# Final output-projection units, final RMSNorm and the y store split by column halves, with explicit activation-table preloads

A Trainium2 kernel in raw Bass, reviewed for correctness before it was run.

## The reference

~~~python
import math
import jax, jax.numpy as jnp
from jax import lax
import numpy as np
D_MODEL = 1024
BATCH = 1
SEQ = 512
DEPTH = 2
DEC_BATCH = 8
DEC_SEQ = 8
PAST_LEN = 4096
PAGE_SIZE = 128
EXPAND = 2
D_MIX = EXPAND * D_MODEL
D_SSD = D_MIX // 2
D_RET = D_MIX // 4
D_POOL = D_MIX // 4
SSD_HEAD_DIM = 64
SSD_HEADS = D_SSD // SSD_HEAD_DIM
SSD_GROUPS = 2
SSD_HPG = SSD_HEADS // SSD_GROUPS
SSD_STATE = 128
CONV_WIDTH = 4
CONV_DIM = D_SSD + 2 * SSD_GROUPS * SSD_STATE
SSD_CHUNK = 128
RET_HEADS = 8
RET_HEAD_DIM = D_RET // RET_HEADS
RET_CHUNK = 128
ROPE_BASE = 10000.0
POOL_WINDOWS = (2, 4, 8, 16)
POOL_GROUPS = len(POOL_WINDOWS)
POOL_GROUP_DIM = D_POOL // POOL_GROUPS
POOL_BUF = max(POOL_WINDOWS) - 1
EPS = 1e-6
IN_SIZES = (D_SSD, CONV_DIM, SSD_HEADS, D_RET, D_RET, D_RET, D_RET, D_POOL, D_POOL)
D_IN_PROJ = sum(IN_SIZES)
kernel_name = "hymba_style_ssd_retention_pool_decoder_step"
def rmsnorm(x, w):
    xf = x.astype(jnp.float32)
    y = xf * lax.rsqrt(jnp.mean(xf * xf, axis=-1, keepdims=True) + EPS)
    return (y * w.astype(jnp.float32)).astype(x.dtype)
def split_cols(a, sizes):
    idx = np.cumsum(np.array(sizes))[:-1].tolist()
    return jnp.split(a, idx, axis=-1)
def to_chunks(a, c):
    b, l = a.shape[:2]
    return jnp.moveaxis(a.reshape(b, l // c, c, *a.shape[2:]), 1, 0)
def from_chunks(a):
    a = jnp.moveaxis(a, 0, 1)
    return a.reshape(a.shape[0], -1, *a.shape[3:])
def causal_conv(xbc, buf, w, b):
    ext = jnp.concatenate([buf.astype(xbc.dtype), xbc], axis=1)
    l = xbc.shape[1]
    y = ext[:, 0:l] * w[0]
    for t in range(1, CONV_WIDTH):
        y = y + ext[:, t:t + l] * w[t]
    return jax.nn.silu(y + b), ext[:, -(CONV_WIDTH - 1):]
def ssd_chunked(x, dt, a, bm, cm, h0):
    l = x.shape[1]
    c = math.gcd(l, SSD_CHUNK)
    causal = jnp.tril(jnp.ones((c, c), dtype=bool))[None, :, :, None, None]
    def step(h, inp):
        xc, dtc, bc, cc = inp
        cum = jnp.cumsum(dtc * a, axis=1)
        seg = cum[:, :, None] - cum[:, None, :]
        decay = jnp.exp(jnp.where(causal, seg, -jnp.inf))
        xdt = xc * dtc[..., None]
        scores = jnp.einsum('btgn,bsgn->btsg', cc, bc)
        y = jnp.einsum('btsg,btsgh,bsghp->btghp', scores, decay, xdt)
        y = y + jnp.einsum('btgn,bghpn->btghp', cc, h) * jnp.exp(cum)[..., None]
        last = cum[:, -1]
        w_end = jnp.exp(last[:, None] - cum)
        h_new = h * jnp.exp(last)[..., None, None] + jnp.einsum('bsgn,bsgh,bsghp->bghpn', bc, w_end, xdt)
        return h_new, y
    h_t, ys = lax.scan(step, h0, (to_chunks(x, c), to_chunks(dt, c), to_chunks(bm, c), to_chunks(cm, c)))
    return from_chunks(ys), h_t
def rotary(x, pos):
    half = x.shape[-1] // 2
    inv = ROPE_BASE ** (-jnp.arange(half, dtype=jnp.float32) / half)
    ang = pos.astype(jnp.float32)[:, None] * inv[None, :]
    cos = jnp.cos(ang)[None, :, None, :]
    sin = jnp.sin(ang)[None, :, None, :]
    x1, x2 = x[..., :half], x[..., half:]
    return jnp.concatenate([x1 * cos - x2 * sin, x1 * sin + x2 * cos], axis=-1)
def retention_chunked(q, k, v, s0):
    l = q.shape[1]
    c = math.gcd(l, RET_CHUNK)
    lg = jnp.log1p(-jnp.exp2(-5.0 - jnp.arange(RET_HEADS, dtype=jnp.float32)))
    idx = jnp.arange(c, dtype=jnp.float32)
    rel = idx[:, None] - idx[None, :]
    dmask = jnp.where(rel[None] >= 0, jnp.exp(jnp.maximum(rel, 0.0)[None] * lg[:, None, None]), 0.0)
    inner_decay = jnp.exp((idx + 1.0)[:, None] * lg[None, :])
    end_decay = jnp.exp((c - 1.0 - idx)[:, None] * lg[None, :])
    chunk_decay = jnp.exp(c * lg)
    def step(s, inp):
        qc, kc, vc = inp
        scores = jnp.einsum('bthd,bshd->bhts', qc, kc) * dmask[None]
        y = jnp.einsum('bhts,bshe->bthe', scores, vc)
        y = y + jnp.einsum('bthd,bhde->bthe', qc, s) * inner_decay[None, :, :, None]
        s_new = s * chunk_decay[None, :, None, None] + jnp.einsum('bshd,sh,bshe->bhde', kc, end_decay, vc)
        return s_new, y
    s_t, ys = lax.scan(step, s0, (to_chunks(q, c), to_chunks(k, c), to_chunks(v, c)))
    return from_chunks(ys), s_t
def multiscale_pool(u, buf, start_pos, pool_w, pool_scale):
    bsz, l, _ = u.shape
    ext = jnp.concatenate([buf.astype(jnp.float32), u.astype(jnp.float32)], axis=1)
    cs = jnp.concatenate([jnp.zeros((bsz, 1, D_POOL), jnp.float32), jnp.cumsum(ext, axis=1)], axis=1)
    pos = start_pos + jnp.arange(l)
    outs = []
    for g, w in enumerate(POOL_WINDOWS):
        sl = slice(g * POOL_GROUP_DIM, (g + 1) * POOL_GROUP_DIM)
        win = cs[:, POOL_BUF + 1:POOL_BUF + 1 + l, sl] - cs[:, POOL_BUF + 1 - w:POOL_BUF + 1 - w + l, sl]
        cnt = jnp.minimum(pos + 1, w).astype(jnp.float32)[None, :, None]
        outs.append(win / cnt - ext[:, POOL_BUF:, sl])
    pooled = jnp.concatenate(outs, axis=-1).reshape(bsz, l, POOL_GROUPS, POOL_GROUP_DIM)
    mixed = jnp.einsum('blgc,gcd->blgd', pooled, pool_w.astype(jnp.float32)).reshape(bsz, l, D_POOL)
    return mixed * pool_scale.astype(jnp.float32), ext[:, -POOL_BUF:]
def mixer_layer(x, ssm_h, conv_buf, ret_s, pool_buf, start_pos, norm_w, w_in, conv_w, conv_b,
                dt_bias, a_log, d_skip, ssd_norm_w, ret_norm_w, pool_w, pool_scale, w_out):
    f32 = jnp.float32
    bsz, l, _ = x.shape
    h = rmsnorm(x, norm_w)
    proj = jnp.einsum('bld,de->ble', h, w_in)
    z, xbc, dt_raw, q, k, v, g_ret, u, g_pool = split_cols(proj, IN_SIZES)
    xbc, conv_new = causal_conv(xbc, conv_buf, conv_w, conv_b)
    xbc = xbc.astype(f32)
    xs = xbc[..., :D_SSD].reshape(bsz, l, SSD_GROUPS, SSD_HPG, SSD_HEAD_DIM)
    bm = xbc[..., D_SSD:D_SSD + SSD_GROUPS * SSD_STATE].reshape(bsz, l, SSD_GROUPS, SSD_STATE)
    cm = xbc[..., D_SSD + SSD_GROUPS * SSD_STATE:].reshape(bsz, l, SSD_GROUPS, SSD_STATE)
    dt = jax.nn.softplus(dt_raw.astype(f32) + dt_bias.astype(f32)).reshape(bsz, l, SSD_GROUPS, SSD_HPG)
    a = -jnp.exp(a_log.astype(f32)).reshape(SSD_GROUPS, SSD_HPG)
    h0 = ssm_h.astype(f32).reshape(bsz, SSD_GROUPS, SSD_HPG, SSD_HEAD_DIM, SSD_STATE)
    y, h_new = ssd_chunked(xs, dt, a, bm, cm, h0)
    y = y + xs * d_skip.astype(f32).reshape(SSD_GROUPS, SSD_HPG, 1)
    gw = SSD_HPG * SSD_HEAD_DIM
    y = y.reshape(bsz, l, SSD_GROUPS, gw) * jax.nn.silu(z.astype(f32)).reshape(bsz, l, SSD_GROUPS, gw)
    y_ssd = rmsnorm(y, ssd_norm_w.reshape(SSD_GROUPS, gw)).reshape(bsz, l, D_SSD)
    pos = start_pos + jnp.arange(l)
    qr = rotary(q.astype(f32).reshape(bsz, l, RET_HEADS, RET_HEAD_DIM), pos)
    kr = rotary(k.astype(f32).reshape(bsz, l, RET_HEADS, RET_HEAD_DIM), pos) * (RET_HEAD_DIM ** -0.5)
    vr = v.astype(f32).reshape(bsz, l, RET_HEADS, RET_HEAD_DIM)
    o, s_new = retention_chunked(qr, kr, vr, ret_s.astype(f32))
    y_ret = rmsnorm(o, ret_norm_w.reshape(RET_HEADS, RET_HEAD_DIM)).reshape(bsz, l, D_RET) * jax.nn.silu(g_ret.astype(f32))
    pm, pool_new = multiscale_pool(u, pool_buf, start_pos, pool_w, pool_scale)
    y_pool = pm * jax.nn.silu(g_pool.astype(f32))
    mix = jnp.concatenate([y_ssd.astype(f32), y_ret.astype(f32), y_pool], axis=-1).astype(x.dtype)
    x = x + jnp.einsum('ble,ed->bld', mix, w_out)
    return (x,
            h_new.reshape(bsz, SSD_HEADS, SSD_HEAD_DIM, SSD_STATE).astype(x.dtype),
            conv_new.astype(x.dtype),
            s_new.astype(x.dtype),
            pool_new.astype(x.dtype))
def setup_inputs(seed: int = 0) -> dict:
    key = jax.random.key(seed)
    ks = jax.random.split(key, 20)
    f32 = jnp.float32
    nrm = lambda k, s: jax.random.normal(k, s, f32)
    x_prompt = nrm(ks[0], (BATCH, SEQ, D_MODEL))
    x_sample = nrm(ks[1], (DEC_BATCH, DEC_SEQ, D_MODEL))
    state_ssm = 0.1 * nrm(ks[2], (DEPTH, DEC_BATCH, SSD_HEADS, SSD_HEAD_DIM, SSD_STATE))
    state_conv = nrm(ks[3], (DEPTH, DEC_BATCH, CONV_WIDTH - 1, CONV_DIM))
    state_ret = 0.1 * nrm(ks[4], (DEPTH, DEC_BATCH, RET_HEADS, RET_HEAD_DIM, RET_HEAD_DIM))
    state_pool = nrm(ks[5], (DEPTH, DEC_BATCH, POOL_BUF, D_POOL))
    norm_w = 1.0 + 0.02 * nrm(ks[6], (DEPTH, D_MODEL))
    w_in = nrm(ks[7], (DEPTH, D_MODEL, D_IN_PROJ)) * D_MODEL ** -0.5
    conv_w = nrm(ks[8], (DEPTH, CONV_WIDTH, CONV_DIM)) * CONV_WIDTH ** -0.5
    conv_b = 0.02 * nrm(ks[9], (DEPTH, CONV_DIM))
    dt0 = jnp.exp(jax.random.uniform(ks[10], (DEPTH, SSD_HEADS), f32, math.log(1e-3), math.log(1e-1)))
    dt_bias = dt0 + jnp.log(-jnp.expm1(-dt0))
    a_log = jnp.log(jax.random.uniform(ks[11], (DEPTH, SSD_HEADS), f32, 1.0, 16.0))
    d_skip = 1.0 + 0.1 * nrm(ks[12], (DEPTH, SSD_HEADS))
    ssd_norm_w = 1.0 + 0.02 * nrm(ks[13], (DEPTH, D_SSD))
    ret_norm_w = 1.0 + 0.02 * nrm(ks[14], (DEPTH, D_RET))
    pool_w = nrm(ks[15], (DEPTH, POOL_GROUPS, POOL_GROUP_DIM, POOL_GROUP_DIM)) * POOL_GROUP_DIM ** -0.5
    pool_scale = 1.0 + 0.1 * nrm(ks[16], (DEPTH, D_POOL))
    w_out = nrm(ks[17], (DEPTH, D_MIX, D_MODEL)) * D_MIX ** -0.5
    final_norm_w = 1.0 + 0.02 * nrm(ks[18], (D_MODEL,))
    return {"x_prompt": x_prompt, "x_sample": x_sample,
            "state_ssm": state_ssm, "state_conv": state_conv, "state_ret": state_ret, "state_pool": state_pool,
            "norm_w": norm_w, "w_in": w_in, "conv_w": conv_w, "conv_b": conv_b,
            "dt_bias": dt_bias, "a_log": a_log, "d_skip": d_skip,
            "ssd_norm_w": ssd_norm_w, "ret_norm_w": ret_norm_w,
            "pool_w": pool_w, "pool_scale": pool_scale, "w_out": w_out, "final_norm_w": final_norm_w}
def reference(x_prompt, x_sample, state_ssm, state_conv, state_ret, state_pool,
              norm_w, w_in, conv_w, conv_b, dt_bias, a_log, d_skip,
              ssd_norm_w, ret_norm_w, pool_w, pool_scale, w_out, final_norm_w):
    dtp = x_prompt.dtype
    zero_ssm = jnp.zeros((BATCH, SSD_HEADS, SSD_HEAD_DIM, SSD_STATE), dtp)
    zero_conv = jnp.zeros((BATCH, CONV_WIDTH - 1, CONV_DIM), dtp)
    zero_ret = jnp.zeros((BATCH, RET_HEADS, RET_HEAD_DIM, RET_HEAD_DIM), dtp)
    zero_pool = jnp.zeros((BATCH, POOL_BUF, D_POOL), dtp)
    yp, ys = x_prompt, x_sample
    p_ssm, p_conv, p_ret, p_pool = [], [], [], []
    s_ssm, s_conv, s_ret, s_pool = [], [], [], []
    for i in range(DEPTH):
        lp = (norm_w[i], w_in[i], conv_w[i], conv_b[i], dt_bias[i], a_log[i], d_skip[i],
              ssd_norm_w[i], ret_norm_w[i], pool_w[i], pool_scale[i], w_out[i])
        yp, a1, a2, a3, a4 = mixer_layer(yp, zero_ssm, zero_conv, zero_ret, zero_pool, 0, *lp)
        ys, b1, b2, b3, b4 = mixer_layer(ys, state_ssm[i], state_conv[i], state_ret[i], state_pool[i], PAST_LEN, *lp)
        p_ssm.append(a1); p_conv.append(a2); p_ret.append(a3); p_pool.append(a4)
        s_ssm.append(b1); s_conv.append(b2); s_ret.append(b3); s_pool.append(b4)
    y_prompt = rmsnorm(yp, final_norm_w)
    y_sample = rmsnorm(ys, final_norm_w)
    return (y_prompt, y_sample,
            jnp.stack(p_ssm), jnp.stack(p_conv), jnp.stack(p_ret), jnp.stack(p_pool),
            jnp.stack(s_ssm), jnp.stack(s_conv), jnp.stack(s_ret), jnp.stack(s_pool))
_drawn_inputs = setup_inputs
def setup_inputs(seed=0):
    import zlib
    import numpy as np
    out = dict(_drawn_inputs(seed))
    spreads = {}
    factors = {'ssd_norm_w': 3.532, 'ret_norm_w': 22.563, 'final_norm_w': 8.461, 'pool_scale': 5.128}
    for name, (base, spread) in spreads.items():
        noise = np.random.default_rng([zlib.crc32(name.encode()), seed]).standard_normal(out[name].shape)
        drawn = base * np.exp(spread * noise) if base else spread * noise
        out[name] = __import__('jax').numpy.asarray(drawn.astype(out[name].dtype))
    for name, factor in factors.items():
        out[name] = (out[name] * factor).astype(out[name].dtype)
    return out
~~~

## The kernel before

This version passed the check below.

Parts that the change does not touch are left out, as marked.

~~~python
from contextlib import ExitStack
import numpy as np
import concourse.bass as bass
from concourse import mybir
F32 = mybir.dt.float32
F32R = mybir.dt.float32r
ALU = mybir.AluOpType
ACT = mybir.ActivationFunctionType
P = 128
DEPTH = 2
D_MODEL = 1024
SEQ = 512
NB, NT = 8, 8
SMP = NB * NT
TOK = SEQ + SMP
HALF = TOK // 2
KT = D_MODEL // P
HEADS = 16
HD = 64
PAIRS = HEADS // 2
GROUPS = 2
CH = 128
TILES = SEQ // CH + 1
RH = 8
RP = RH // 2
CW = 4
CONV_CHUNKS = 12
WINDOWS = (2, 4, 8, 16)
PB = 15
PAST = 4096
EPS = 1e-6
U_DT = 0
U_Q = 1
U_K = U_Q + RP
U_V = U_K + RP
U_CONV = U_V + RP
U_POOL = U_CONV + CONV_CHUNKS
U_GRET = U_POOL + 4
U_GPOOL = U_GRET + RP
U_Z = U_GPOOL + 4
U_OUT = U_Z + PAIRS
LAG = 2
EARLY = 4
OUT_CHUNKS = D_MODEL // P
UNITS = U_OUT + 2 * OUT_CHUNKS
CONV_ORDER = (8, 9, 10, 11, 0, 1, 2, 3, 4, 5, 6, 7)
RAW = 2
STRIPS = 4
def seq_of(q, i):
    return 4 * (i % 2) + 2 * (i // 2) + q
RET_SEQ_OF = [n // 2 + NB // 2 * (n % 2) for n in range(NB)]
SEQ_OF = [seq_of(q, i) for q in range(2) for i in range(STRIPS)]
S_STK = U_CONV - 1
S_RET = U_CONV
S_RST = S_RET + 2 * TILES
S_SSD = S_RST + NB // 2
S_SST = S_SSD + 2 * TILES
S_GATE = S_SST + NB // 2
S_RN = S_GATE - 1
S_PL = S_RN + 1
S_RL = S_GATE + 2
S_NORM = U_OUT
POOL_SLOTS = (U_POOL, U_POOL + 1, S_SSD + 2, S_SSD + 4)
assert S_SST == U_GPOOL + 4 and S_RL + 1 < U_OUT and S_SST >= U_Z and S_GATE + PAIRS // 2 <= U_OUT
HALO = 3 + SEQ + NB * (3 + NT)
CVO = HALO - 3
PHALO = PB + SEQ + NB * (PB + NT)
V_NW, V_CW, V_CB = 0, 8, 8 + 48
V_DS = V_CB + 12
V_SN = V_DS + 8
V_RN = V_SN + 8
V_PS = V_RN + 4
V_N = V_PS + 4
# ... lines 74 to 82 left out
TAB, TAB_N = table_places()
# ... lines 84 to 102 left out
def trunk(nc: bass.Bass, a):
    with ExitStack() as ctx:
# ... lines 105 to 116 left out
        def sem(name, per_layer=0):
            s = ctx.enter_context(nc.semaphore(name))
# ... lines 119 to 189 left out
        acc = ctx.enter_context(nc.psum_tensor("acc", [P, 2, 2, 512], F32))
        mb = ctx.enter_context(nc.psum_tensor("misc", [P, 4, 512], F32))
# ... lines 192 to 194 left out
        ident, blk = T("ident"), T("blk")
        def acc_of(unit):
            return acc[:, unit % 2, :, 0:HALF]
        def halves(ap):
            return ap.rearrange("p (a n) -> p a n", a=2)
        def cols(t):
# ... lines 201 to 289 left out
        b_rstd = sem("branch_rstd", RP + GROUPS)
        b_ln = sem("branch_norm_sum_read", RP + GROUPS)
        b_used = sem("branch_rstd_used", RP)
        y_full = sem("ssd_out_full", KT)
        y_hi = sem("ssd_out_high", KT)
        y_lo = sem("ssd_out_split", KT)
        states_out = sem("small_states_stored", 32)
        x_out = sem("x_stored", 64)
        x_back = [sem(f"x_reloaded_{i}", 16) for i in range(4)]
        ret_free = sem("ret_work_free", 1)
        ssd_free = sem("ssd_work_free", 1)
        halo_saved = sem("halo_saved", 16)
        pool_out = sem("pool_gated", 4)
        ret_full = sem("ret_gated", RP)
        eps_ok = sem("eps_set")
        f_out = sem("y_stored")
        f_ok = sem("y_ready")
        chain_v, chain_a, chain_p = sem("vector_order"), sem("scalar_order"), sem("pool_order")
        def whole(l, u):
            return l * UNITS + u
        def raw_h(part, j):
            return mix[:, j // 4, part, j % 4, :]
        block = ctx.enter_context(nc.Block())
        @block.sync
        def _(sp):
            l = 0
            of = counted(lambda: l)
            def load(unit):
                sp.dma_start(w_raw[:, unit % RAW, :, :], a["w"][unit]).then_inc(s_raw[unit % RAW], 16)
            def spread(t):
                done = cum_in[t % 2]
# ... lines 321 to 332 left out
            def beside(l, s):
# ... lines 334 to 369 left out
                if S_SSD <= s < S_SST and (s - S_SSD) % 2 == 1:
# ... lines 371 to 373 left out
                    if t == TILES - 2:
                        sp.wait_ge(*of(s_h, TILES - 1))
                        sp.dma_start(a["ssm_p"][l], hT[:, :]).then_inc(hp_out, 16)
                        sp.wait_ge(*of(s_Y, TILES - 1))
# ... lines 378 to 398 left out
            def keep(i):
                sp.wait_ge(*of(x_new, OUT_CHUNKS + 2 * i + 2, 0))
                sp.dma_start(a["x_kept"][:, 2 * i:2 * i + 2, :], x[:, 2 * i:2 * i + 2, :]).then_inc(x_out, 16)
            sp.dma_start(vec[:, :], a["vec"][0]).then_inc(vec_in, 16)
# ... lines 403 to 407 left out
            for l in range(DEPTH):
# ... lines 409 to 413 left out
                sp.dma_start(pw[:, :, :], a["pw"][l]).then_inc(s_par, 16)
                for u in range(UNITS):
                    unit = whole(l, u)
                    if unit >= RAW:
                        sp.wait_ge(*of(w_split, unit - RAW + 1, 0))
                        load(unit)
                    if u >= 4:
                        beside(l, u - 4)
                    if l + 1 < DEPTH and u == U_OUT + 10:
                        sp.wait_ge(*of(y_full, KT))
                        sp.dma_start(vec[:, :], a["vec"][l + 1]).then_inc(vec_in, 16)
                    if l + 1 < DEPTH and u == UNITS - 2:
                        keep(0)
                    if l and u in (0, 2, 4):
                        keep(1 + u // 2)
            for i in range(4):
                sp.wait_ge(f_ok, 2 * i + 2)
                sp.dma_start(a["y"][:, 2 * i:2 * i + 2, :], x[:, 2 * i:2 * i + 2, :]).then_inc(f_out, 16)
            sp.wait_ge(f_out, 16 * 4)
        @block.tensor
        def _(pe):
            l = 0
            of = counted(lambda: l)
            def operands(u, k, c):
                if u < EARLY:
                    return raw_h(0, k)[:, c], raw_h(1, k)[:, c]
                if U_OUT <= u < U_OUT + OUT_CHUNKS:
                    return mix[:, k // 4, 0, k % 4, c], mix[:, k // 4, 1, k % 4, c]
                return hin[:, 0, k, c], hin[:, 1, k, c]
            def products(u, half, k):
                unit = whole(l, u)
                out = acc_of(unit)[:, half, :]
                hi, lo = operands(u, k, slice(half * HALF, (half + 1) * HALF))
                wh, wl = w_hi[:, unit % 2, k, :], w_lo[:, unit % 2, k, :]
                pe.matmul(out, wh, hi, start=k == 0, stop=False)
                pe.matmul(out, wh, lo, start=False, stop=False)
                return pe.matmul(out, wl, hi, start=False, stop=k == KT - 1)
            def project_first():
                for step in range(KT + LAG):
                    if step == KT:
                        norm_sum(0)
                    for u, k in ((0, step), (1, step - LAG)):
                        if not 0 <= k < KT:
                            continue
                        if u == 0:
                            pe.wait_ge(*of(p_lo, k + 1))
                        if k == 0:
                            pe.wait_ge(*of(w_split, u + 1))
                        for half in range(2):
                            mm = products(u, half, k)
                        if k == KT - 1:
                            mm.then_inc(proj, 1)
            def project_again():
                pe.wait_ge(*of(w_split, 1))
                pe.wait_ge(*of(x_new, 2 * OUT_CHUNKS - 1, l - 1))
                for k in range(KT):
                    if k == KT // 2:
                        norm_sum(l)
                    pe.wait_ge(*of(p_lo, k + 1))
                    for half in range(2):
                        mm = products(0, half, k)
                mm.then_inc(proj, 1)
            def project(u, between=None):
                pe.wait_ge(*of(w_split, u + 1))
                o = u - U_OUT
                if u == 1:
                    pe.wait_ge(*of(x_new, 2 * OUT_CHUNKS, l - 1))
                elif o < 2:
                    pe.wait_ge(*of(evac, u - 1))
                else:
                    pe.wait_ge(*of(x_new, o - 1))
                for half in range(2):
                    for k in range(KT):
# ... lines 487 to 495 left out
                mm.then_inc(proj, 1)
            def norm_sum(at):
                last = tmp[:, (KT - 1) % 2, :]
                pe.wait_ge(*of(sq_add, KT - 1, at))
                for half in range(2):
                    pe.matmul(mb[:, 2 + half, 0:HALF], ones, halves(ssq[:, :])[:, half, :], start=True, stop=False)
# ... lines 502 to 505 left out
            def ssd_turn(t):
# ... lines 507 to 510 left out
                else:
                    pe.wait_ge(*of(s_h, t))
                    pe.wait_ge(*of(s_y, t))
                for j in range(PAIRS):
# ... lines 515 to 629 left out
            def ret_sums(q):
# ... lines 631 to 636 left out
                for j in range(RP):
                    for e in range(2):
                        r = slice(e * HD, (e + 1) * HD)
                        c = slice(j * P + e * HD, j * P + (e + 1) * HD)
                        for i in range(STRIPS):
                            mm = pe.matmul(mb[r, i, j * HD:(j + 1) * HD], kwm[2 * q + i // 2][strip(i % 2), c],
                                           vtok[strip(i % 2), c], start=True, stop=True)
                mm.then_inc(rs_S, 1)
            def ret_norm_sum(i):
# ... lines 646 to 648 left out
                if i >= 2:
                    pe.wait_ge(*of(b_ln, i - 1))
                for half in range(2):
                    mm = pe.matmul(mb[:, 2 * (i % 2) + half, 0:HALF], blk, halves(ret_sq[i])[:, half, :],
                                   start=True, stop=True)
                mm.then_inc(b_sum, 1)
            def ssd_norm_sum(g):
                pe.wait_ge(*of(b_add, 4 * (g + 1)))
                pe.wait_ge(*of(b_ln, RP))
                for half in range(2):
                    mm = pe.matmul(mb[:, 2 * g + half, 0:HALF], ones, halves(z_gate[g])[:, half, :],
                                   start=True, stop=True)
                mm.then_inc(b_sum, 1)
            def pool_mm_(g):
                pe.wait_ge(*of(pooled_ok, g + 1))
                pe.wait_ge(*of(evac, U_GPOOL + g + 1))
                dst = acc_of(whole(l, U_GPOOL + g))
                for half in range(2):
                    mm = pe.matmul(dst[:, half, :], pw[:, g, :], halves(vT[:, g, :])[:, half, :],
                                   start=True, stop=True)
                mm.then_inc(pool_mm, 1)
            for l in range(DEPTH):
                if l == 0:
                    project_first()
                else:
                    project_again()
                for u in range(1, UNITS):
                    if U_GPOOL + 2 <= u < U_GPOOL + 6:
                        pe.wait_ge(*of(pool_out, u - U_GPOOL - 1))
                    if u == S_RST:
                        project(u, ret_inter)
                    elif S_RST < u <= S_RST + 2:
                        project(u, lambda: ret_sums(u - S_RST - 1))
                    elif u == S_SST:
                        def beside():
                            pool_mm_(3)
                            ssd_inter(0)
                        project(u, beside)
                    elif u == S_SST + 1:
                        project(u, lambda: ssd_inter(1))
                        ssd_inter_turn()
                    elif S_SST + 2 <= u < S_SST + 4:
                        q = u - S_SST - 2
                        project(u, lambda: ssd_sums(q, 0))
                        ssd_sums(q, 1)
                    elif u == S_NORM + 2:
                        project(u, lambda: ssd_norm_sum(0))
                        ssd_norm_sum(1)
                    elif u == S_RN + 2:
                        project(u, lambda: (ret_norm_sum(2), ret_norm_sum(3)))
                    elif U_GPOOL < u < U_GPOOL + 4 and (u - S_SSD) % 2 == 0:
                        project(u, lambda: pool_mm_(u - U_GPOOL - 1))
                    elif u > 1 or l:
                        project(u)
                    if U_GPOOL < u < U_GPOOL + 4 and (u - S_SSD) % 2 == 1:
                        pool_mm_(u - U_GPOOL - 1)
                    if u == S_STK:
                        pe.wait_ge(*of(tab_in, 16))
                        pe.wait_ge(*of(stk_ok, 1))
                        for t in range(TILES):
                            mm = pe.transpose(mb[:, t // 4, (t % 4) * 96:(t % 4 + 1) * 96], stk[:, cols(t)] if t < TILES - 1 else gm[0:96, 0, :],
                                              ident[0:96, 0:96])
                        mm.then_inc(stk_T, 1)
                    if S_RET <= u < S_RST:
                        t = (u - S_RET) // 2
                        (ret_turn if (u - S_RET) % 2 == 0 else ret_y)(t)
                    if S_SSD <= u < S_SST:
                        t = (u - S_SSD) // 2
                        (ssd_turn if (u - S_SSD) % 2 == 0 else ssd_y)(t)
                    if u == S_RN + 1:
                        ret_norm_sum(0)
                        ret_norm_sum(1)
            norm_sum(DEPTH)
        @block.scalar
        def _(eng):
            l = 0
            lane = Lane(eng, chain_a, counted(lambda: l))
            go, settle, of = lane.go, lane.settle, lane.of
            act = nc.scalar.activation
            def high(unit):
                eng.wait_ge(*of(s_raw[unit % RAW], 16 * (unit // RAW + 1)))
                if unit >= 2:
                    eng.wait_ge(*of(proj, unit - 1, 0))
                go(act(w_hi[:, unit % 2, :, :], w_raw[:, unit % RAW, :, :], ACT.Copy), w_hid, unit + 1, 0)
            def raw_high(j, at):
                go(act(raw_h(0, j), x[:, j, :], ACT.Copy, scale=vec[:, V_NW + j:V_NW + j + 1]), p_hi, j + 1, at)
            def split_y(j):
                eng.wait_ge(*of(y_full, j + 1))
                go(act(hin[:, 0, j, :], xbc[:, j, :], ACT.Copy), y_hi, j + 1)
            def square(j, at):
                go(act(tmp[:, j % 2, :], x[:, j, :], ACT.Square), sqd, j + 1, at)
            def rs(src, n):
                go(act(halves(rstd[:, :]), src, ACT.Ln, scale=1.0 / n, bias=eps[:, 0:1]))
                settle()
                return act(rstd[:, :], rstd[:, :], ACT.Exp, scale=-0.5)
            def norm_rstd(at):
                eng.wait_ge(*of(nsum, 1, at))
                go(rs(mb[:, 2:4, 0:HALF], D_MODEL), n_rstd, 1, at)
            def read_out(u):
                src = acc_of(whole(l, u))
                if u < U_V:
                    i = u - U_Q
                    if u == EARLY:
                        eng.wait_ge(*of(evac, EARLY))
                        eng.wait_ge(*of(h_lo, KT))
                    go(act(halves(qk[:, i, :]), src, ACT.Copy, scale=1.0 if i < RP else HD ** -0.5), evac, u + 1)
                elif u < U_CONV:
                    go(act(halves(vT[:, u - U_V, :]), src, ACT.Copy), evac, u + 1)
                elif u < U_GRET:
                    i = u - U_CONV
                    w, end = (3, HALO) if i < CONV_CHUNKS else (PB, PHALO)
                    eng.wait_ge(*of(halo_in, i + 1))
                    hb = halo[:, i % 2, 0:end]
                    go(act(hb[:, w:w + HALF], src[:, 0, :], ACT.Copy))
                    go(act(hb[:, w + HALF:w + SEQ], src[:, 1, 0:SEQ - HALF], ACT.Copy))
                    go(act(hb[:, w + SEQ:].rearrange("p (b n) -> p b n", b=NB)[:, :, w:],
# ... lines 765 to 779 left out
            def ssd_row_exps(t):
                m = decay[:, t % 2, :, :]
                eng.wait_ge(*of(cum_in[t % 2], 16 * (t // 2 + 1)))
                if t < TILES - 1:
                    if t == 1:
                        eng.wait_ge(*of(ret_free, 1))
                    else:
                        eng.wait_ge(*of(s_Y, t))
                    go(act(cdec_t[:, :, :], m, ACT.Exp))
                    if t > 1:
                        eng.wait_ge(*of(s_h, t))
                    go(act(el[:, :], m[:, :, CH - 1], ACT.Exp), s_row, t)
                else:
                    ms = m[:, :, 0:SMP].rearrange("p h (b k) -> p h b k", b=NB)
                    go(act(els[:, :, :], ms[:, :, :, NT - 1], ACT.Exp), s_row, t)
                    eng.wait_ge(*of(ecs_in, 32))
                    go(act(ecs[:, :, :], ecs[:, :, :], ACT.Exp), ecs_ok, 1)
            def ssd_clamp(t, part=0, parts=1):
                n = rows(t)
# ... lines 799 to 802 left out
                for h in range(HEADS * part // parts, HEADS * (part + 1) // parts):
                    m = decay[0:n, t % 2, h, 0:n]
                    go(act(m, m, ACT.Relu, scale=-1.0, bias=tokv[0:n, t, h:h + 1]))
            def ssd_decay(t):
                n = rows(t)
                m = decay[0:n, t % 2, :, 0:n]
                settle()
                go(act(m, m, ACT.Exp, scale=-1.0), s_exp, t + 1)
            def two_rstd(i, n):
                for q in range(2):
                    eng.wait_ge(*of(b_sum, i + q + 1))
                    if i + q >= 2:
                        eng.wait_ge(*of(b_used, i + q - 1))
                    go(act(halves(rstds[q]), mb[:, 2 * q:2 * q + 2, 0:HALF], ACT.Ln, scale=1.0 / n, bias=eps[:, 0:1]),
                       b_ln, i + q + 1)
                settle()
                for q in range(2):
                    go(act(rstds[q], rstds[q], ACT.Exp, scale=-0.5), b_rstd, i + q + 1)
            def ret_slot(t):
                n = rows(t)
                eng.wait_ge(*of(rT, t + 1))
                if t > 0:
                    eng.wait_ge(*of(r_S, t))
                go(act(vtok[0:n, :], mb[0:n, 3, :], ACT.Copy), r_v, t + 1)
            eng.wait_ge(*of(eps_ok, 1))
            eng.wait_ge(*of(vec_in, 16))
            for j in range(KT):
                if j % 2 == 0:
                    eng.wait_ge(*of(s_x[j // 2], 16))
                if j == 2:
                    high(0)
                raw_high(j, 0)
                if j == 4:
                    high(1)
            for j in range(KT):
                if j >= 2:
                    eng.wait_ge(*of(sq_add, j - 1))
                square(j, 0)
            for l in range(DEPTH):
                for u in range(UNITS):
                    if u == S_SST + 1:
                        eng.wait_ge(*of(hs_I, 2))
                        go(act(itok[:, :], mb[:, 2:4, :].rearrange("p a n -> p (a n)"), ACT.Copy), hs_E, 1)
                    m = u - U_OUT - OUT_CHUNKS
                    if m >= 0:
                        eng.wait_ge(*of(x_new, OUT_CHUNKS + m + 1))
                        if l + 1 < DEPTH:
                            if m == 0:
                                eng.wait_ge(*of(vec_in, 16, l + 1))
                            raw_high(m, l + 1)
                        if m >= 2:
                            eng.wait_ge(*of(sq_add, m - 1, l + 1))
                        square(m, l + 1)
                    if u == 0:
                        norm_rstd(l)
                    if whole(l, u) + 2 < DEPTH * UNITS:
                        high(whole(l, u) + 2)
                    eng.wait_ge(*of(proj, u + 1))
                    even = S_SSD <= u < S_SST and (u - S_SSD) % 2 == 0
                    if even:
                        t = (u - S_SSD) // 2
# ... lines 864 to 877 left out
                    if u == EARLY:
                        eng.wait_ge(*of(s_par, 48))
                        eng.wait_ge(*of(evac, 1))
                        go(act(dt_raw, dt_raw, ACT.Identity, bias=hvec[:, 0:1]))
                        settle()
                        go(act(dt_e, dt_raw, ACT.Abs))
                        settle()
                        go(act(dt_e, dt_e, ACT.Exp, scale=-1.0), dt_s1, 1)
                        go(act(na[:, :], hvec[:, 1:2], ACT.Exp))
                    if u == 6:
                        eng.wait_ge(*of(dt_s2, 1))
                        settle()
                        go(act(dt_l, dt_u, ACT.Ln), dt_s3, 1)
                    if u == 10:
                        eng.wait_ge(*of(cum_ok, 1))
                        go(act(dt_w, dt_s, ACT.Exp), wl_ok, 1)
                    if U_CONV < u <= U_POOL:
                        i = u - U_CONV - 1
                        k = CONV_ORDER[i]
                        eng.wait_ge(*of(halo_used, i + 1))
                        cb = vec[:, V_CB + k:V_CB + k + 1]
                        go(act(xbc[:, k, 0:SEQ], cvt[:, i % 2, 0:SEQ], ACT.Silu, bias=cb))
                        sampled = cvt[:, i % 2, 3 + SEQ:HALO].rearrange("p (b n) -> p b n", b=NB)[:, :, 0:NT]
                        go(act(xbc_two[:, k, SEQ:].rearrange("p (a b n) -> p a b n", a=2, b=NB),
                               sampled.unsqueeze(1).to_broadcast([P, 2, NB, NT]), ACT.Silu, bias=cb),
                           xbc_ok, i + 1)
                    if S_RET <= u < S_RST and (u - S_RET) % 2 == 0:
                        ret_slot((u - S_RET) // 2)
                    if S_RET <= u < S_RET + 4:
                        ssd_clamp(0, u - S_RET, 4)
                    if u == S_RET + 4:
                        ssd_decay(0)
                    if S_SSD <= u < S_SST - 1 and not even:
                        t = (u - S_SSD) // 2 + 1
                        ssd_row_exps(t)
                        ssd_clamp(t, 0, 2)
                    if u == S_RN:
                        eng.wait_ge(*of(rs_y, 1))
                        eng.wait_ge(*of(pool_out, 4))
                        for i in range(RP):
                            go(act(ret_sq[i], qk[:, i, :], ACT.Square), b_sq, i + 1)
                    if u == S_RN + 1:
                        two_rstd(0, HD)
                        two_rstd(2, HD)
                    if u == S_RL:
                        for i in range(RP):
                            eng.wait_ge(*of(ret_full, i + 1))
                            go(act(mix[:, 1, 0, i, :], qk[:, i, :], ACT.Copy), mix_hi, i + 1)
                    if S_NORM <= u < S_NORM + GROUPS:
                        g = u - S_NORM
                        for j in range(4 * g, 4 * g + 4):
                            eng.wait_ge(*of(g_z_used, j + 1))
                            if j < 2:
                                eng.wait_ge(*of(b_sum, RP))
                            else:
                                eng.wait_ge(*of(b_add, j - 1))
                            go(act(tmp[:, j % 2, :], xbc[:, j, :], ACT.Square), b_sq, RP + j + 1)
                    if u == S_NORM + GROUPS:
                        two_rstd(RP, PAIRS // GROUPS * P)
                    if S_NORM + GROUPS < u < S_NORM + GROUPS + 5:
                        for j in (2 * (u - S_NORM - GROUPS - 1), 2 * (u - S_NORM - GROUPS - 1) + 1):
                            split_y(j)
            norm_rstd(DEPTH)
        @block.vector
        def _(eng):
            l = 0
            lane = Lane(eng, chain_v, counted(lambda: l))
            go, settle, of = lane.go, lane.settle, lane.of
            V = nc.vector
            def split(unit):
                eng.wait_ge(*of(w_hid, unit + 1, 0))
                go(V.tensor_tensor(w_lo[:, unit % 2, :, :], w_raw[:, unit % RAW, :, :],
                                   w_hi[:, unit % 2, :, :].bitcast(F32), ALU.subtract), w_split, unit + 1, 0)
            def raw_low(j, at):
                eng.wait_ge(*of(p_hi, j + 1, at))
                go(V.scalar_tensor_tensor(out=raw_h(1, j), in0=x[:, j, :], scalar=v_(V_NW + j),
                                          in1=raw_h(0, j).bitcast(F32), op0=ALU.mult, op1=ALU.subtract), p_lo, j + 1, at)
            def add_square(j, at):
                eng.wait_ge(*of(sqd, j + 1, at))
                settle()
                if j == 0:
                    go(V.tensor_copy(ssq[:, :], tmp[:, j % 2, :]), sq_add, j + 1, at)
                else:
                    go(V.tensor_tensor(ssq[:, :], ssq[:, :], tmp[:, j % 2, :], ALU.add), sq_add, j + 1, at)
            def read_early(u):
                eng.wait_ge(*of(proj, u + 1))
                eng.wait_ge(*of(n_rstd, 1))
                settle()
                src = acc_of(whole(l, u))
                if u == U_DT:
                    go(V.tensor_tensor(halves(dt_raw), src[0:HEADS], halves(rstd[0:HEADS, :]), ALU.mult), evac, u + 1)
                else:
                    go(V.tensor_tensor(halves(qk[:, u - U_Q, :]), src, halves(rstd[:, :]), ALU.mult), evac, u + 1)
            def scaled(first, end):
                for j in range(first, end + 1):
                    if j < end:
                        if l and j == 0:
                            eng.wait_ge(*of(x_out, 64, l - 1))
                        go(V.scalar_tensor_tensor(out=x[:, j, :], in0=x[:, j, :], scalar=v_(V_NW + j),
                                                  in1=rstd[:, :], op0=ALU.mult, op1=ALU.mult), h_full, j + 1)
                    if j > first:
                        eng.wait_ge(*of(h_hi, j))
                        go(V.tensor_tensor(hin[:, 1, j - 1, :], x[:, j - 1, :],
# ... lines 981 to 1133 left out
            def ssd_b_seq():
                eng.wait_ge(*of(s_bt, TILES))
                settle()
                for q in range(2):
                    go(V.tensor_scalar(bseq_[:, q, :], btok[:, :, :].rearrange("p g n -> p (g n)"),
                                       T("bmask")[:, q:q + 1], None, ALU.mult), b_seq, q + 1)
            def ssd_decayed(first, end):
                eng.wait_ge(*of(hs_I, first // STRIPS + 1))
                eng.wait_ge(*of(s_row, TILES - 1))
                settle()
# ... lines 1144 to 1275 left out
            def pool_gate(i):
                eng.wait_ge(*of(pool_mm, i + 1))
                settle()
                go(V.scalar_tensor_tensor(out=halves(vT[:, i, :]), in0=acc_of(whole(l, U_GPOOL + i)), scalar=v_(V_PS + i),
                                          in1=halves(tmp[:, i % 2, :]), op0=ALU.mult, op1=ALU.mult),
                   pool_out, i + 1)
            def ret_out(i):
# ... lines 1283 to 1296 left out
            go(V.memset(pad[:, :], 0.0))
            go(V.memset(stk[:, :], 0.0))
            go(V.memset(ones, 1.0))
            V.memset(eps[:, :], EPS).then_inc(eps_ok, 1)
            settle()
            eng.wait_ge(*of(vec_in, 16))
            for j in range(KT):
                if j == 3:
                    split(0)
                if j == 5:
                    split(1)
                raw_low(j, 0)
            for j in range(KT - 1):
                add_square(j, 0)
            for l in range(DEPTH):
                for u in range(UNITS):
                    before(u)
                    even = S_SSD <= u < S_SST and (u - S_SSD) % 2 == 0
                    if even:
                        ssd_1((u - S_SSD) // 2)
                    o = u - U_OUT
                    if o < OUT_CHUNKS and whole(l, u) + 2 < DEPTH * UNITS:
                        split(whole(l, u) + 2)
                    if o >= 0:
                        m = o % OUT_CHUNKS
                        eng.wait_ge(*of(proj, u + 1))
                        if o < OUT_CHUNKS and o % 2 == 0:
                            eng.wait_ge(*of(x_back[o // 2], 16))
                        settle()
                        go(V.tensor_tensor(halves(x[:, m, :]), halves(x[:, m, :]), acc_of(whole(l, u)), ALU.add),
                           x_new, o + 1)
                        if o >= OUT_CHUNKS:
                            if l + 1 < DEPTH:
                                raw_low(m, l + 1)
                            if m < KT - 1:
                                add_square(m, l + 1)
                            if whole(l, u) + 2 < DEPTH * UNITS:
                                split(whole(l, u) + 2)
                    if u < EARLY:
                        read_early(u)
                        if u < 3:
                            settle()
                            scaled(3 * u, min(3 * u + 3, KT))
                    if l == 0 and u == U_Q:
                        eng.wait_ge(*of(tab_in, 16))
                    if U_Q + 3 <= u < U_V + 3:
# ... lines 1343 to 1390 left out
                    if S_NORM <= u < S_NORM + GROUPS:
                        g = u - S_NORM
                        for j in range(4 * g, 4 * g + 4):
                            eng.wait_ge(*of(b_sq, RP + j + 1))
                            settle()
                            if j % 4 == 0:
                                go(V.tensor_copy(z_gate[g], tmp[:, j % 2, :]), b_add, j + 1)
                            else:
                                go(V.tensor_tensor(z_gate[g], z_gate[g], tmp[:, j % 2, :], ALU.add), b_add, j + 1)
                    if S_NORM + GROUPS <= u < S_NORM + GROUPS + 4:
                        for j in (2 * (u - S_NORM - GROUPS), 2 * (u - S_NORM - GROUPS) + 1):
                            y = xbc[:, j, :]
                            eng.wait_ge(*of(b_rstd, RP + j // 4 + 1))
                            go(V.scalar_tensor_tensor(out=y, in0=y, scalar=v_(V_SN + j), in1=rstds[j // 4],
                                                      op0=ALU.mult, op1=ALU.mult), y_full, j + 1)
                    if S_NORM + GROUPS < u < S_NORM + GROUPS + 5:
                        for j in (2 * (u - S_NORM - GROUPS - 1), 2 * (u - S_NORM - GROUPS - 1) + 1):
                            eng.wait_ge(*of(y_hi, j + 1))
                            go(V.tensor_tensor(hin[:, 1, j, :], xbc[:, j, :], hin[:, 0, j, :].bitcast(F32),
                                               ALU.subtract), y_lo, j + 1)
            eng.wait_ge(*of(n_rstd, 1, DEPTH))
            lane.close()
            for j in range(KT):
                V.scalar_tensor_tensor(out=x[:, j, :], in0=x[:, j, :], scalar=T("fnw")[:, j:j + 1], in1=rstd[:, :],
                                       op0=ALU.mult, op1=ALU.mult).then_inc(f_ok, 1)
        @block.gpsimd
        def _(eng):
            l = 0
            lane = Lane(eng, chain_p, counted(lambda: l))
            go, settle, of = lane.go, lane.settle, lane.of
            G = nc.gpsimd
            def fill(i):
                conv_ = i < CONV_CHUNKS
                w, end = (3, HALO) if conv_ else (PB, PHALO)
                st = cst[:, CONV_ORDER[i], :, :] if conv_ else pst[:, i - CONV_CHUNKS, :, :]
                hb = halo[:, i % 2, 0:end]
                settle()
                go(G.memset(hb[:, 0:w], 0.0))
                settle()
                go(G.tensor_copy(hb[:, w + SEQ:].rearrange("p (b n) -> p b n", b=NB)[:, :, 0:w], st),
                   halo_in, i + 1)
            def save(i):
                conv_ = i < CONV_CHUNKS
                u = U_CONV + i if conv_ else U_POOL + i - CONV_CHUNKS
                w, end = (3, HALO) if conv_ else (PB, PHALO)
                to = cso[:, CONV_ORDER[i], :, :] if conv_ else pso[:, i - CONV_CHUNKS, :, :]
                hb = halo[:, i % 2, 0:end]
                eng.wait_ge(*of(evac, u + 1))
                settle()
# ... lines 1440 to 1475 left out
def tables():
# ... lines 1477 to 1496 left out
    o = np.tile(rot_order(), 2)
# ... lines 1498 to 1513 left out
    put("cnt", np.tile(np.concatenate([w / np.minimum(k + 1.0, w) for w in WINDOWS])[None, :], (P, 1)))
    return t
def resets():
    col = np.arange(TOK)
    start = np.where(col < SEQ, col % CH == 0, (col - SEQ) % NT == 0)
    return np.tile(np.where(start, 0.0, 1.0)[None, :], (HEADS, 1)).astype(np.float32)
_OUTS = {
# ... lines 1521 to 1576 left out
def program(bacc, arrays):
    nc = bacc.Bacc("TRN2", target_bir_lowering=False, num_devices=1)
    a = {k: nc.dram_tensor(f"in_{k}", q.shape, F32, kind="ExternalInput").ap() for k, q in arrays.items()}
    for k, shape in _OUTS.items():
        a[k] = nc.dram_tensor(f"out_{k}", shape, F32, kind="ExternalOutput").ap()
    a["cum"] = nc.dram_tensor("cum_rows", (HEADS * TOK,), F32, kind="Internal").ap()
    a["x_kept"] = nc.dram_tensor("x_kept", (P, KT, TOK), F32, kind="Internal").ap()
# ... lines 1584 to 1593 left out
~~~

## The change

The tail of the last layer is serial: the last two projection units, the last two squares, the norm sum, the reciprocal root, the scaling and the store follow one another over all 576 columns. The change runs units `UNITS - 2` and `UNITS - 1` of the last layer half by half (288 columns), so that the norm, scaling and store of the first half overlap the matmuls of the second. Six new semaphores carry this pipeline. It also loads the table set that holds both Ln and Exp ahead of the norms, to save table switches.

~~~diff
--- before.py
+++ after.py
@@ -301,8 +301,14 @@
         halo_saved = sem("halo_saved", 16)
         pool_out = sem("pool_gated", 4)
         ret_full = sem("ret_gated", RP)
         eps_ok = sem("eps_set")
+        p_half = sem("last_units_projected")
+        x_half = sem("last_chunks_updated")
+        sq_half = sem("last_chunks_squared")
+        add_half = sem("last_squares_added")
+        sum_half = sem("last_norm_sum")
+        rstd_half = sem("last_norm_rstd")
         f_out = sem("y_stored")
         f_ok = sem("y_ready")
         chain_v, chain_a, chain_p = sem("vector_order"), sem("scalar_order"), sem("pool_order")
         def whole(l, u):
@@ -425,12 +431,14 @@
                     if l + 1 < DEPTH and u == UNITS - 2:
                         keep(0)
                     if l and u in (0, 2, 4):
                         keep(1 + u // 2)
-            for i in range(4):
-                sp.wait_ge(f_ok, 2 * i + 2)
-                sp.dma_start(a["y"][:, 2 * i:2 * i + 2, :], x[:, 2 * i:2 * i + 2, :]).then_inc(f_out, 16)
-            sp.wait_ge(f_out, 16 * 4)
+            for half in range(2):
+                c = slice(half * HALF, (half + 1) * HALF)
+                for i in range(4):
+                    sp.wait_ge(f_ok, KT * half + 2 * i + 2)
+                    sp.dma_start(a["y"][:, 2 * i:2 * i + 2, c], x[:, 2 * i:2 * i + 2, c]).then_inc(f_out, 16)
+            sp.wait_ge(f_out, 16 * 8)
         @block.tensor
         def _(pe):
             l = 0
             of = counted(lambda: l)
@@ -666,14 +674,38 @@
                 for half in range(2):
                     mm = pe.matmul(dst[:, half, :], pw[:, g, :], halves(vT[:, g, :])[:, half, :],
                                    start=True, stop=True)
                 mm.then_inc(pool_mm, 1)
+            def project_last():
+                def half_of(u, half, between=None):
+                    for k in range(KT):
+                        mm = products(u, half, k)
+                        if k == KT // 2 - 1 and between is not None:
+                            between()
+                    mm.then_inc(p_half, 1)
+                def sum_of(half):
+                    out = mb[:, 2 + half, 0:HALF]
+                    pe.wait_ge(add_half, half + 1)
+                    pe.matmul(out, ones, halves(ssq[:, :])[:, half, :], start=True, stop=False)
+                    pe.wait_ge(sq_half, 2 * half + 2)
+                    pe.matmul(out, ones, halves(tmp[:, (KT - 1) % 2, :])[:, half, :], start=False,
+                              stop=True).then_inc(sum_half, 1)
+                o = 2 * OUT_CHUNKS
+                pe.wait_ge(*of(w_split, UNITS - 1))
+                pe.wait_ge(*of(x_new, o - 3))
+                half_of(UNITS - 2, 0)
+                pe.wait_ge(*of(w_split, UNITS))
+                pe.wait_ge(*of(x_new, o - 2))
+                half_of(UNITS - 1, 0)
+                half_of(UNITS - 2, 1, lambda: sum_of(0))
+                half_of(UNITS - 1, 1)
+                sum_of(1)
             for l in range(DEPTH):
                 if l == 0:
                     project_first()
                 else:
                     project_again()
-                for u in range(1, UNITS):
+                for u in range(1, UNITS if l + 1 < DEPTH else UNITS - 2):
                     if U_GPOOL + 2 <= u < U_GPOOL + 6:
                         pe.wait_ge(*of(pool_out, u - U_GPOOL - 1))
                     if u == S_RST:
                         project(u, ret_inter)
@@ -717,9 +749,9 @@
                         (ssd_turn if (u - S_SSD) % 2 == 0 else ssd_y)(t)
                     if u == S_RN + 1:
                         ret_norm_sum(0)
                         ret_norm_sum(1)
-            norm_sum(DEPTH)
+            project_last()
         @block.scalar
         def _(eng):
             l = 0
             lane = Lane(eng, chain_a, counted(lambda: l))
@@ -823,8 +855,9 @@
                 eng.wait_ge(*of(rT, t + 1))
                 if t > 0:
                     eng.wait_ge(*of(r_S, t))
                 go(act(vtok[0:n, :], mb[0:n, 3, :], ACT.Copy), r_v, t + 1)
+            eng.preload_act_table_set("natural_log_exp_and_others")
             eng.wait_ge(*of(eps_ok, 1))
             eng.wait_ge(*of(vec_in, 16))
             for j in range(KT):
                 if j % 2 == 0:
@@ -838,9 +871,9 @@
                 if j >= 2:
                     eng.wait_ge(*of(sq_add, j - 1))
                 square(j, 0)
             for l in range(DEPTH):
-                for u in range(UNITS):
+                for u in range(UNITS if l + 1 < DEPTH else UNITS - 2):
                     if u == S_SST + 1:
                         eng.wait_ge(*of(hs_I, 2))
                         go(act(itok[:, :], mb[:, 2:4, :].rearrange("p a n -> p (a n)"), ACT.Copy), hs_E, 1)
                     m = u - U_OUT - OUT_CHUNKS
@@ -916,8 +949,9 @@
                         eng.wait_ge(*of(pool_out, 4))
                         for i in range(RP):
                             go(act(ret_sq[i], qk[:, i, :], ACT.Square), b_sq, i + 1)
                     if u == S_RN + 1:
+                        eng.preload_act_table_set("natural_log_exp_and_others")
                         two_rstd(0, HD)
                         two_rstd(2, HD)
                     if u == S_RL:
                         for i in range(RP):
@@ -932,13 +966,30 @@
                             else:
                                 eng.wait_ge(*of(b_add, j - 1))
                             go(act(tmp[:, j % 2, :], xbc[:, j, :], ACT.Square), b_sq, RP + j + 1)
                     if u == S_NORM + GROUPS:
+                        eng.preload_act_table_set("natural_log_exp_and_others")
                         two_rstd(RP, PAIRS // GROUPS * P)
                     if S_NORM + GROUPS < u < S_NORM + GROUPS + 5:
                         for j in (2 * (u - S_NORM - GROUPS - 1), 2 * (u - S_NORM - GROUPS - 1) + 1):
                             split_y(j)
-            norm_rstd(DEPTH)
+            def square_half(m, half):
+                eng.wait_ge(x_half, 2 * half + m - (KT - 2) + 1)
+                go(act(halves(tmp[:, m % 2, :])[:, half, :], halves(x[:, m, :])[:, half, :], ACT.Square),
+                   sq_half, 2 * half + m - (KT - 2) + 1)
+            def rstd_of(half):
+                r = halves(rstd[:, :])[:, half, :]
+                eng.wait_ge(sum_half, half + 1)
+                go(act(r, mb[:, 2 + half, 0:HALF], ACT.Ln, scale=1.0 / D_MODEL, bias=eps[:, 0:1]))
+                settle()
+                go(act(r, r, ACT.Exp, scale=-0.5), rstd_half, half + 1)
+            eng.wait_ge(*of(sq_add, KT - 2, DEPTH))
+            square_half(KT - 2, 0)
+            square_half(KT - 1, 0)
+            rstd_of(0)
+            square_half(KT - 2, 1)
+            square_half(KT - 1, 1)
+            rstd_of(1)
         @block.vector
         def _(eng):
             l = 0
             lane = Lane(eng, chain_v, counted(lambda: l))
@@ -1308,9 +1359,9 @@
                 raw_low(j, 0)
             for j in range(KT - 1):
                 add_square(j, 0)
             for l in range(DEPTH):
-                for u in range(UNITS):
+                for u in range(UNITS if l + 1 < DEPTH else UNITS - 2):
                     before(u)
                     even = S_SSD <= u < S_SST and (u - S_SSD) % 2 == 0
                     if even:
                         ssd_1((u - S_SSD) // 2)
@@ -1407,13 +1458,37 @@
                         for j in (2 * (u - S_NORM - GROUPS - 1), 2 * (u - S_NORM - GROUPS - 1) + 1):
                             eng.wait_ge(*of(y_hi, j + 1))
                             go(V.tensor_tensor(hin[:, 1, j, :], xbc[:, j, :], hin[:, 0, j, :].bitcast(F32),
                                                ALU.subtract), y_lo, j + 1)
-            eng.wait_ge(*of(n_rstd, 1, DEPTH))
+            def x_of(m, half):
+                n = 2 * half + m - (KT - 2) + 1
+                xh = halves(x[:, m, :])[:, half, :]
+                eng.wait_ge(p_half, n)
+                settle()
+                go(V.tensor_tensor(xh, xh, acc_of(whole(DEPTH - 1, UNITS - KT + m))[:, half, :], ALU.add), x_half, n)
+            def square_of(half):
+                s_h = halves(ssq[:, :])[:, half, :]
+                eng.wait_ge(sq_half, 2 * half + 1)
+                settle()
+                go(V.tensor_tensor(s_h, s_h, halves(tmp[:, KT % 2, :])[:, half, :], ALU.add), add_half, half + 1)
+            def out_of(first, end, half):
+                eng.wait_ge(rstd_half, half + 1)
+                settle()
+                for j in range(first, end):
+                    xh = halves(x[:, j, :])[:, half, :]
+                    go(V.scalar_tensor_tensor(out=xh, in0=xh, scalar=T("fnw")[:, j:j + 1],
+                                              in1=halves(rstd[:, :])[:, half, :], op0=ALU.mult, op1=ALU.mult),
+                       f_ok, KT * half + j + 1)
+            x_of(KT - 2, 0)
+            square_of(0)
+            x_of(KT - 1, 0)
+            x_of(KT - 2, 1)
+            square_of(1)
+            out_of(0, 5, 0)
+            x_of(KT - 1, 1)
+            out_of(5, KT, 0)
+            out_of(0, KT, 1)
             lane.close()
-            for j in range(KT):
-                V.scalar_tensor_tensor(out=x[:, j, :], in0=x[:, j, :], scalar=T("fnw")[:, j:j + 1], in1=rstd[:, :],
-                                       op0=ALU.mult, op1=ALU.mult).then_inc(f_ok, 1)
         @block.gpsimd
         def _(eng):
             l = 0
             lane = Lane(eng, chain_p, counted(lambda: l))
~~~

## The check

The check is the build for the chip, then a run in the instruction-level simulator with its race detector on. The run must end, and the outputs must be finite and agree with the reference within bounds. The ways it can end:

A. it passes
B. a data race: two accesses to the same memory (SBUF, PSUM or DRAM) that nothing orders, a PSUM bank conflict among them
C. a semaphore race: a wait that different increments can meet, or an increment or clear that is not ordered with a wait and can change what the wait sees
D. deadlock or hang: instructions wait on each other for ever, whether the build finds the cycle, the simulator stops, or the run times out
E. NaN or inf turns up in an output or on the way
F. wrong values: finite, but they differ from the reference by more than the check allows
G. a read of memory that was never written or still holds another tile's data, or an access out of bounds
H. the build refuses the kernel: no space, an operand or instruction that the hardware rules do not allow, or a check of the builder such as low-precision accumulation
I. the chip stops the program with an error

## The review, before the run

**Who still relies on the removed increments.** Tensor, scalar and vector all stop at `UNITS - 2` in the last layer, so there `proj` ends two short, `x_new` at 14, `sqd` and `sq_add` at 6.
- The tensor engine's `x_new` waits of 15 and 16 (`project_again`, `project(1)`) use `l - 1`, and `keep` uses layer 0.
- The waits on `n_rstd` and `nsum` at `DEPTH` are removed together with their producers.
- With `UNITS = 61`, the last whole units are 120 and 121. `high` and `split` for them run at u = 57 and 58, which remain in the loops. `high(121)` needs `proj` 120, which unit 119 gives.
- Sync still loads both raw weights.

**Accumulator banks.** Unit 120 uses parity 0, last used by unit 118 (o = 12). `of(x_new, o - 3)` is 13, its evacuation. Unit 121 waits for 14, the evacuation of unit 119. These are the old thresholds. Each half has its own bank, so the vector reads one bank while the PE fills another.

**Counts.**
- `p_half`: PE order is (6,h0), (7,h0), (6,h1), (7,h1), giving 1 to 4. `x_of` waits for `2 * half + m - (KT - 2) + 1`, the same numbering.
- `x_half` and `sq_half` follow that numbering in program order on the vector and scalar engines.
- `f_ok` runs 1–5, 6–8, 9–16. Sync waits for 2, 4, 6, 8, 10, 12, 14, 16.
- `f_out`: eight DMAs of 16 make 128, and only the total is waited for.
- Each new semaphore has one incrementing engine.

**Deadlock trace.** The PE pauses in unit 120's second half at `sum_of(0)`, needing `add_half` 1 and `sq_half` 2. Both depend only on `p_half` 1 and 2, already issued. The scalar's `rstd_of(0)` comes before `square_half(KT - 2, 1)`, and `sum_half` 1 precedes `p_half` 3. Then `x_half` 3, `sq_half` 3 and `add_half` 2 follow. `out_of(0, 5, 0)` needs only `rstd_half` 1. `x_of(KT - 1, 1)` gives `x_half` 4, which feeds `sq_half` 4 and `sum_of(1)`. There is no cycle.

**`tmp` and `ssq`.** The scalar waits for `sq_add` 6 before overwriting either `tmp` slot. `KT % 2` is 0, the slot of chunk 6; `(KT - 1) % 2` is 1, the slot of chunk 7. The vector's `square_of(1)` adds to the second half of `ssq` and the PE's `sum_of(0)` reads the first; the bytes are disjoint.

**`mb` banks 2 and 3.** Their earlier reader is `two_rstd(RP, ...)` on the scalar engine. `sum_of(0)` starts after `add_half`, which follows a later scalar instruction. Each half's `start=True` touches only its own bank. The interleaved unit-120 group lies in `acc`.

**`x`, `rstd` and the store.** `out_of` overwrites `x[7, h0]` only after `rstd_half` 1, which follows its square. `x[6, h0]` is covered by `sq_half` 1, and chunks 0–5 by the `sqd` waits in `add_square`. The second half is covered by `sq_half` 3 and `rstd_half` 2. First-half stores read columns 0–287 while the vector writes 288–575. `settle()` precedes each dependent vector read, and the Ln to Exp pair is settled.

**Shapes and numerics.** All half views are [128, 288]. The sum order is unchanged: squares 0–6 in `ssq`, then chunk 7 in PSUM. No byte is read unwritten, and no SBUF or PSUM is added.

**Activation tables.** The Trainium skill's page on ScalarE activation LUTs names `natural_log_exp_and_others` as holding both functions, with Copy among the filler in every set. Silu still needs another set, which the build's load insertion must supply.

**Least trust.** `eng.preload_act_table_set(...)` is new here, and its interplay with that insertion is not visible. The hidden `Lane.close()`, now called after the last vector work, comes second; it has nothing left to order.

A 0.87, B 0.03, C 0.01, D 0.02, E 0.005, F 0.015, G 0.01, H 0.035, I 0.005

Forecast: A.

## The result

The version passed the check. It also gave the right result on a Trainium2 chip.

## Which parts matter

Each of these was run through the same check:

- the change without its part at lines 1312 to 1415 (from `for u in range(UNITS):`) of the kernel before: deadlocked ("DeadlockException: Deadlock detected! / simulate(): machine quiescent with 48 timeline(s) still parked — deadlock: /   core 0 I-11341: parked on SemWait { wait: SyncWait { sync_type: semaphore, id: 112, ant_name: Some("projected"), wait_mode: sem_ge_imm, wait_value: Some(121), wait_reg: None }, receive_overhead_ns: 11 }")

## Why

With `UNITS = 61`, whole units 120 and 121 are the last two of layer 1. The change takes them out of the tensor, scalar and vector loops together, and the run with a part left out shows what happens when the vector's part of this is missing.

**The shared count `proj`.** On the tensor engine, layer 0 gives 61 increments. Layer 1 gives 59, for u = 0 to 58, and `project_last()` follows, which increments only `p_half` and `sum_half`. So `proj` ends at 120. In the run that kept the old vector part, the vector loop finishes u = 58 and goes on to u = 59. There `eng.wait_ge(*of(proj, u + 1))` asks for 61 + 60 = 121, which agrees with "wait_value: Some(121)" on "projected". The tensor engine has passed its last `proj` increment by then, so the vector waits for one that no code issues. By the code, the tensor engine also stops at `pe.wait_ge(add_half, half + 1)` and the scalar engine at its first `x_half` wait, since that run lacks the vector code that gives both. The part left out holds the loop bound and the new vector tail, so the run does not separate them.

**The pause inside unit 120's second half.** `half_of(UNITS - 2, 1, lambda: sum_of(0))` needs `add_half` 1 and `sq_half` 2 before it can give `p_half` 3. The vector runs `square_of(0)` before `x_of(KT - 2, 1)`, and the scalar runs `square_half(KT - 1, 0)` before `square_half(KT - 2, 1)`. Both need only `p_half` 1 and 2. If either pair were swapped, the engine would wait for `p_half` 3 or `x_half` 3 behind the very sum it owes: a deadlock (not run).

**Banks.** `acc` is `[P, 2, 2, 512]` in fp32, so each half of each parity is one 2 KiB bank. The vector reads one half while the tensor engine fills the other. Reuse of the two parities waits for `x_new` 13 and 14, the evacuations of units 118 and 119. The sum that interrupts unit 120 goes to `mb`. The Trainium skill's PSUM page says a starting matmul clears the written-bits of its own bank in the quadrants it writes, so the open group keeps its partial sum. Sharing a bank would have lost it (not run).

**`tmp` and `ssq`.** `eng.wait_ge(*of(sq_add, KT - 2, DEPTH))` asks for 6, exactly what the shortened loop gives for m = 0 to 5. Asking for the old 7 would hang (not run). The `x_half` 1 that `square_half(KT - 2, 0)` waits for next is also raised after those adds in the vector's program order, behind a `settle()`, so the code does not show that leaving the `sq_add` wait out would lose a square.

**Scaling and store.** `out_of` waits for `rstd_half`, which comes after the squares of the same half. The thresholds `KT * half + 2 * i + 2` are 2, 4, 6, 8, 10, 12, 14, 16 against sixteen `f_ok` increments in that order. Without `KT * half` the second half's stores could start before their columns were scaled (not run).

**Not settled.** No run separates the preloads; the pass shows that the build accepted them and that the values stayed right, not what they save. `Lane`, `before` and most of the GpSimd block are among the lines left out, so the ordering inside `go` and `settle` rests on the clean race detector.

## On a chip

This version also gave the right result on a Trainium2 chip, so its status and values are settled for that run. The PSUM page of the Trainium skill says a bank collision depends on two streams overlapping in time, and its page on ScalarE activation LUTs says a function missing from the active set writes wrong values without a fault. The check counts a PSUM bank conflict among the data races it looks for. A simulator pass alone is not shown to exclude the missing function, and one chip run does not show every timing.

## The review in hindsight

The forecast was right. Two steps decided it. The first was listing what loses its increments: "there `proj` ends two short, `x_new` at 14, `sqd` and `sq_add` at 6", followed by a check of which waits remain. The left-out run agrees with the first of these numbers: its waiter for 121 is never met, and by the code the total is 120. The second was the deadlock trace from `p_half` 1 and 2 through `sum_of(0)` to `p_half` 3, which uses the program order on each engine and finds no cycle; the pass agrees.

The review named `eng.preload_act_table_set(...)` as the least trusted place and kept a small chance of a build refusal. That was sound, since nothing printed shows how the call meets the build's own table loads; the build accepted it. The trace did not say which swap of calls on one engine would close a cycle. That is a gap in explanation, not a wrong step.

## What to carry to other kernels

When the last trips of a loop are moved into a tail with its own semaphores, recompute the final value of every counter the loop used to raise, and compare it with every remaining wait on all engines. Where a loop bound is shortened on one engine, each remaining wait for the dropped increments must be removed or redirected on the other engines; the run with the vector part left out hung one increment short. The sync loop here keeps its bound, because the `w_split` counts it waits for are still reached. Where a sum is placed inside another unit's matmuls, check that the other engines finish what the sum needs before they wait for that unit, and that the two accumulations lie in different PSUM banks or in different quadrants of one bank.
